# Packing of the first normalisation weights with the first x slice, per-slice start-up interleaving, and staged first-layer normalisation

A Trainium2 kernel in Tile, reviewed for correctness before it was run.

## The reference

~~~python
import jax, jax.numpy as jnp
from jax import lax
import numpy as np
D_MODEL = 1024
BATCH = 1
SEQ = 256
DEPTH = 2
D_MIX = 2 * D_MODEL
ATTN_HEAD_DIM = 128
N_ATTN_HEADS = D_MODEL // ATTN_HEAD_DIM
D_ATTN = N_ATTN_HEADS * ATTN_HEAD_DIM
MOBA_BLOCK = 256
MOBA_TOPK = 3
Q_BLOCK = 128
SSD_HEAD_DIM = 64
D_SSD = D_MIX - D_ATTN
N_SSD_HEADS = D_SSD // SSD_HEAD_DIM
SSD_GROUPS = 2
SSD_STATE = 128
SSD_CONV = 4
SSD_CHUNK = 256
D_CONV_CH = D_SSD + 2 * SSD_GROUPS * SSD_STATE
D_IN_PROJ = 4 * D_ATTN + D_SSD + D_CONV_CH + N_SSD_HEADS
SEQ_ALIGN = 256
EPS = 1e-6
kernel_name = "hymba_moba_ssd_hybrid"
def rms_norm(x, w):
    xf = x.astype(jnp.float32)
    y = xf * lax.rsqrt(jnp.mean(xf * xf, axis=-1, keepdims=True) + EPS)
    return (y * w.astype(jnp.float32)).astype(x.dtype)
def alibi_slopes():
    h = jnp.arange(1, N_ATTN_HEADS + 1, dtype=jnp.float32)
    return jnp.exp2(-8.0 * h / N_ATTN_HEADS)
def moba_attention(q, k, v):
    b, s, h, dh = q.shape
    nb = s // MOBA_BLOCK
    nqc = s // Q_BLOCK
    n_sel = min(MOBA_TOPK, nb)
    scale = dh ** -0.5
    slopes = alibi_slopes()
    qh = q.transpose(0, 2, 1, 3)
    kblk = k.transpose(0, 2, 1, 3).reshape(b, h, nb, MOBA_BLOCK, dh)
    vblk = v.transpose(0, 2, 1, 3).reshape(b, h, nb, MOBA_BLOCK, dh)
    k_mean = jnp.mean(kblk.astype(jnp.float32), axis=3)
    gate = jnp.einsum('bhsd,bhnd->bhsn', qh.astype(jnp.float32), k_mean)
    q_blk = jnp.arange(s) // MOBA_BLOCK
    past = jnp.arange(nb)[None, :] < q_blk[:, None]
    gate = jnp.where(past, gate, -jnp.inf)
    _, sel = lax.top_k(gate, n_sel)
    q_c = qh.reshape(b, h, nqc, Q_BLOCK, dh).transpose(0, 2, 1, 3, 4).reshape(b * nqc, h, Q_BLOCK, dh)
    sel_c = sel.reshape(b, h, nqc, Q_BLOCK, n_sel).transpose(0, 2, 1, 3, 4).reshape(b * nqc, h, Q_BLOCK, n_sel)
    b_id = jnp.repeat(jnp.arange(b), nqc)
    c_id = jnp.tile(jnp.arange(nqc), b)
    head_ix = jnp.arange(h)[:, None, None]
    key_off = jnp.arange(MOBA_BLOCK)
    def one_block(args):
        qc, selc, bi, ci = args
        kb = lax.dynamic_index_in_dim(kblk, bi, 0, keepdims=False)
        vb = lax.dynamic_index_in_dim(vblk, bi, 0, keepdims=False)
        t = ci * Q_BLOCK + jnp.arange(Q_BLOCK)
        own = (ci * Q_BLOCK) // MOBA_BLOCK
        k_sel = kb[head_ix, selc]
        v_sel = vb[head_ix, selc]
        s_sel = jnp.einsum('hqd,hqkcd->hqkc', qc, k_sel, preferred_element_type=jnp.float32) * scale
        pos_sel = selc[..., None] * MOBA_BLOCK + key_off
        s_sel = s_sel - slopes[:, None, None, None] * (t[None, :, None, None] - pos_sel).astype(jnp.float32)
        valid = jnp.arange(n_sel)[None, :] < (t // MOBA_BLOCK)[:, None]
        s_sel = jnp.where(valid[None, :, :, None], s_sel, -jnp.inf)
        k_own = lax.dynamic_index_in_dim(kb, own, 1, keepdims=False)
        v_own = lax.dynamic_index_in_dim(vb, own, 1, keepdims=False)
        s_own = jnp.einsum('hqd,hcd->hqc', qc, k_own, preferred_element_type=jnp.float32) * scale
        dist = t[:, None] - (own * MOBA_BLOCK + key_off)[None, :]
        s_own = s_own - slopes[:, None, None] * dist.astype(jnp.float32)[None]
        s_own = jnp.where((dist >= 0)[None], s_own, -jnp.inf)
        scores = jnp.concatenate([s_sel.reshape(h, Q_BLOCK, n_sel * MOBA_BLOCK), s_own], axis=-1)
        p = jax.nn.softmax(scores, axis=-1).astype(v.dtype)
        p_sel = p[..., :n_sel * MOBA_BLOCK].reshape(h, Q_BLOCK, n_sel, MOBA_BLOCK)
        p_own = p[..., n_sel * MOBA_BLOCK:]
        return (jnp.einsum('hqkc,hqkcd->hqd', p_sel, v_sel)
                + jnp.einsum('hqc,hcd->hqd', p_own, v_own))
    out = lax.map(one_block, (q_c, sel_c, b_id, c_id))
    return out.reshape(b, nqc, h, Q_BLOCK, dh).transpose(0, 1, 3, 2, 4).reshape(b, s, h * dh)
def causal_depthwise_conv(u, w, bias):
    out = lax.conv_general_dilated(u, w[:, None, :], window_strides=(1,),
                                   padding=[(SSD_CONV - 1, 0)],
                                   dimension_numbers=('NWC', 'WIO', 'NWC'),
                                   feature_group_count=u.shape[-1])
    return out + bias
def ssd_scan(xs, bm, cm, dt, a_log, d_skip):
    b, s = xs.shape[:2]
    nc = s // SSD_CHUNK
    hg = N_SSD_HEADS // SSD_GROUPS
    a = -jnp.exp(a_log.astype(jnp.float32)).reshape(SSD_GROUPS, hg)
    x = xs.reshape(b, nc, SSD_CHUNK, SSD_GROUPS, hg, SSD_HEAD_DIM)
    bc = bm.reshape(b, nc, SSD_CHUNK, SSD_GROUPS, SSD_STATE)
    cc = cm.reshape(b, nc, SSD_CHUNK, SSD_GROUPS, SSD_STATE)
    dtc = dt.reshape(b, nc, SSD_CHUNK, SSD_GROUPS, hg)
    xdt = x * dtc[..., None]
    a_cs = jnp.cumsum((dtc * a).transpose(0, 1, 3, 4, 2), axis=-1)
    causal = jnp.tril(jnp.ones((SSD_CHUNK, SSD_CHUNK), dtype=bool))
    decay = jnp.exp(jnp.where(causal, a_cs[..., :, None] - a_cs[..., None, :], -jnp.inf))
    cb = jnp.einsum('bclgn,bcsgn->bcgls', cc, bc)
    y_diag = jnp.einsum('bcgls,bcghls,bcsghp->bclghp', cb, decay, xdt)
    decay_states = jnp.exp(a_cs[..., -1:] - a_cs)
    states = jnp.einsum('bclgn,bcghl,bclghp->bcghpn', bc, decay_states, xdt)
    chunk_decay = jnp.exp(a_cs[..., -1])
    def step(carry, inp):
        st, dec = inp
        return carry * dec[..., None, None] + st, carry
    init = jnp.zeros((b, SSD_GROUPS, hg, SSD_HEAD_DIM, SSD_STATE), jnp.float32)
    _, prev = lax.scan(step, init, (jnp.moveaxis(states, 1, 0), jnp.moveaxis(chunk_decay, 1, 0)))
    prev = jnp.moveaxis(prev, 0, 1)
    y_off = jnp.einsum('bclgn,bcghpn,bcghl->bclghp', cc, prev, jnp.exp(a_cs))
    y = y_diag + y_off + x * d_skip.astype(jnp.float32).reshape(SSD_GROUPS, hg)[:, :, None]
    return y.reshape(b, s, N_SSD_HEADS * SSD_HEAD_DIM)
def hybrid_layer(x, ln_w, w_in, q_norm_w, k_norm_w, conv_w, conv_b, dt_bias, a_log, d_skip, ssd_norm_w, w_out):
    b, s, _ = x.shape
    h = rms_norm(x, ln_w)
    proj = h @ w_in
    cuts = [D_ATTN, 2 * D_ATTN, 3 * D_ATTN, 4 * D_ATTN, 4 * D_ATTN + D_SSD, 4 * D_ATTN + D_SSD + D_CONV_CH]
    q, k, v, g_attn, z, xbc, dt_raw = jnp.split(proj, cuts, axis=-1)
    q = rms_norm(q.reshape(b, s, N_ATTN_HEADS, ATTN_HEAD_DIM), q_norm_w)
    k = rms_norm(k.reshape(b, s, N_ATTN_HEADS, ATTN_HEAD_DIM), k_norm_w)
    v = v.reshape(b, s, N_ATTN_HEADS, ATTN_HEAD_DIM)
    attn = moba_attention(q, k, v) * jax.nn.silu(g_attn)
    xbc = jax.nn.silu(causal_depthwise_conv(xbc, conv_w, conv_b)).astype(jnp.float32)
    xs, bm, cm = jnp.split(xbc, [D_SSD, D_SSD + SSD_GROUPS * SSD_STATE], axis=-1)
    dt = jax.nn.softplus(dt_raw.astype(jnp.float32) + dt_bias.astype(jnp.float32))
    y = ssd_scan(xs.reshape(b, s, N_SSD_HEADS, SSD_HEAD_DIM),
                 bm.reshape(b, s, SSD_GROUPS, SSD_STATE),
                 cm.reshape(b, s, SSD_GROUPS, SSD_STATE), dt, a_log, d_skip)
    y = y * jax.nn.silu(z.astype(jnp.float32))
    y = rms_norm(y.reshape(b, s, SSD_GROUPS, D_SSD // SSD_GROUPS),
                 ssd_norm_w.reshape(SSD_GROUPS, D_SSD // SSD_GROUPS)).reshape(b, s, D_SSD).astype(x.dtype)
    mixed = jnp.concatenate([attn, y], axis=-1)
    return x + mixed @ w_out
def setup_inputs(seed: int = 0) -> dict:
    key = jax.random.key(seed)
    ks = jax.random.split(key, 13)
    f32 = jnp.float32
    x = jax.random.normal(ks[0], (BATCH, SEQ, D_MODEL), f32)
    ln_w = 1.0 + 0.01 * jax.random.normal(ks[1], (DEPTH, D_MODEL), f32)
    w_in = jax.random.normal(ks[2], (DEPTH, D_MODEL, D_IN_PROJ), f32) * D_MODEL ** -0.5
    q_norm_w = 1.0 + 0.01 * jax.random.normal(ks[3], (DEPTH, ATTN_HEAD_DIM), f32)
    k_norm_w = 1.0 + 0.01 * jax.random.normal(ks[4], (DEPTH, ATTN_HEAD_DIM), f32)
    conv_w = jax.random.normal(ks[5], (DEPTH, SSD_CONV, D_CONV_CH), f32) * SSD_CONV ** -0.5
    conv_b = 0.01 * jax.random.normal(ks[6], (DEPTH, D_CONV_CH), f32)
    dt0 = jnp.exp(jax.random.uniform(ks[7], (DEPTH, N_SSD_HEADS), f32,
                                     minval=float(np.log(1e-3)), maxval=float(np.log(1e-1))))
    dt_bias = dt0 + jnp.log(-jnp.expm1(-dt0))
    a_log = jnp.log(jax.random.uniform(ks[8], (DEPTH, N_SSD_HEADS), f32, minval=1.0, maxval=16.0))
    d_skip = 1.0 + 0.01 * jax.random.normal(ks[9], (DEPTH, N_SSD_HEADS), f32)
    ssd_norm_w = 1.0 + 0.01 * jax.random.normal(ks[10], (DEPTH, D_SSD), f32)
    w_out = jax.random.normal(ks[11], (DEPTH, D_MIX, D_MODEL), f32) * D_MIX ** -0.5
    return {"x": x, "ln_w": ln_w, "w_in": w_in, "q_norm_w": q_norm_w, "k_norm_w": k_norm_w,
            "conv_w": conv_w, "conv_b": conv_b, "dt_bias": dt_bias, "a_log": a_log,
            "d_skip": d_skip, "ssd_norm_w": ssd_norm_w, "w_out": w_out}
def reference(x, ln_w, w_in, q_norm_w, k_norm_w, conv_w, conv_b, dt_bias, a_log, d_skip, ssd_norm_w, w_out):
    s = x.shape[1]
    pad = (-s) % SEQ_ALIGN
    h = jnp.pad(x, ((0, 0), (0, pad), (0, 0)))
    for i in range(DEPTH):
        h = hybrid_layer(h, ln_w[i], w_in[i], q_norm_w[i], k_norm_w[i], conv_w[i], conv_b[i],
                         dt_bias[i], a_log[i], d_skip[i], ssd_norm_w[i], w_out[i])
    return h[:, :s]
_drawn_inputs = setup_inputs
def setup_inputs(seed=0):
    import zlib
    import numpy as np
    out = dict(_drawn_inputs(seed))
    spreads = {}
    factors = {'ln_w': 4.343,
     'q_norm_w': 8.0,
     'k_norm_w': 8.0,
     'conv_b': 4.821,
     'd_skip': 8.0,
     'ssd_norm_w': 6.874}
    for name, (base, spread) in spreads.items():
        noise = np.random.default_rng([zlib.crc32(name.encode()), seed]).standard_normal(out[name].shape)
        drawn = base * np.exp(spread * noise) if base else spread * noise
        out[name] = __import__('jax').numpy.asarray(drawn.astype(out[name].dtype))
    for name, factor in factors.items():
        out[name] = (out[name] * factor).astype(out[name].dtype)
    return out
~~~

## The kernel before

This version passed the check below.

~~~python
from contextlib import ExitStack
import numpy as np
import concourse.bass as bass
import concourse.tile as tile
from concourse import mybir
from concourse._compat import with_exitstack
F32 = mybir.dt.float32
F32R = mybir.dt.float32r
AF = mybir.ActivationFunctionType
ALU = mybir.AluOpType
AX = mybir.AxisListType
P = 128
S = 256
D = 1024
KT = D // P
NL = 2
NH = 8
NS = 16
NG = 2
EPS = 1e-6
NEG = -1.0e36
C_QN, C_KN, C_CW, C_CB, C_SW, C_DS, C_LN, C_DTB, C_AL = 0, 1, 2, 50, 62, 70, 78, 86, 102
NPAR = 118
V_W = (348, 348, 344)
CHUNKS = [("v%d" % i, 0, 8, V_W[i]) for i in range(3)]
CHUNKS += [(n, 0, 8, 512) for n in ("q0", "k0", "q1", "k1", "x2", "x0", "x1", "g0", "g1", "z0", "z1")]
CHUNKS += [("oa%d" % i, 0, 8, 512) for i in range(2)]
CHUNKS += [("ob%d" % i, 8, 2, 512) for i in range(2)]
CHUNKS += [("oc%d" % i, 10, 6, 512) for i in range(2)]
KR = 2
KS = 2
NB = 8
NX = P * KT * S
def w_size():
    return NL * sum(P * k * w for _, _, k, w in CHUNKS)
class Weights:
    def __init__(self, nc, raw_pool, wh_pool, wl_pool, w):
        self.nc, self.w = nc, w
        self.raw_pool, self.wh_pool, self.wl_pool = raw_pool, wh_pool, wl_pool
        self.loads, self.subs, self.index = [], [], {}
        off = NX
        for l in range(NL):
            for name, _, kt, wd in CHUNKS:
                self.index[(l, name)] = len(self.subs)
                for r in range(kt // KR):
                    for s in range(KR // KS):
                        self.subs.append((len(self.loads), s, wd))
                    self.loads.append((off, wd))
                    off += P * KR * wd
        self.nload = 0
        self.raw = {}
        self.parts = {}
        self.done = [False] * len(self.subs)
        self.freed = 0
        self.prepped = 0
    def load(self, upto):
        while self.nload <= min(upto, len(self.loads) - 1):
            off, wd = self.loads[self.nload]
            n = KR * wd
            t = self.raw_pool.tile([P, KR, 512], F32, tag="raw", name=f"raw{self.nload}")
            src = self.w[off:off + P * n].rearrange("(p k n) -> p k n", p=P, k=KR)
            for ks in self.steps(self.nload):
                self.nc.sync.dma_start(t[:, ks, :wd], src[:, ks, :])
            self.raw[self.nload] = t
            self.nload += 1
    @staticmethod
    def steps(i):
        return [slice(k, k + 1) for k in range(KR)] if i == 0 else [slice(0, KR)]
    def pump(self, upto=None):
        nc = self.nc
        upto = len(self.subs) if upto is None else upto
        while self.prepped < upto and self.prepped - self.freed < NB:
            i = self.prepped
            li, s, wd = self.subs[i]
            self.load(li + RAWB - 1)
            src = self.raw[li]
            h = self.wh_pool.tile([P, KS, 512], F32R, tag="wh", name=f"wh{i}")
            lo = self.wl_pool.tile([P, KS, 512], F32R, tag="wl", name=f"wl{i}")
            for ks in self.steps(i):
                nc.scalar.copy(h[:, ks, :wd], src[:, ks, :wd])
                nc.vector.tensor_tensor(lo[:, ks, :wd], src[:, ks, :wd],
                                        h[:, ks, :wd].bitcast(F32), ALU.subtract)
            self.parts[i] = (h, lo)
            if s == KR // KS - 1:
                del self.raw[li]
            self.prepped += 1
    def free(self, i):
        self.done[i] = True
        while self.freed < len(self.subs) and self.done[self.freed]:
            self.parts.pop(self.freed, None)
            self.freed += 1
RAWB = 4
WARM = 10
URGENT = 400
@with_exitstack
def hybrid_kernel(ctx: ExitStack, tc: tile.TileContext, x, par, w, out):
    nc = tc.nc
    act, dve, pool, pe = nc.scalar, nc.vector, nc.gpsimd, nc.tensor
    const = ctx.enter_context(tc.tile_pool(name="const", bufs=1))
    keep = ctx.enter_context(tc.tile_pool(name="keep", bufs=1))
    tmp = ctx.enter_context(tc.tile_pool(name="tmp", bufs=2))
    small = ctx.enter_context(tc.tile_pool(name="small", bufs=4))
    raw_pool = ctx.enter_context(tc.tile_pool(name="raw_pool", bufs=RAWB))
    wh_pool = ctx.enter_context(tc.tile_pool(name="wh_pool", bufs=NB))
    wl_pool = ctx.enter_context(tc.tile_pool(name="wl_pool", bufs=NB))
    dram = ctx.enter_context(tc.tile_pool(name="dram", bufs=2, space=bass.MemoryType.DRAM))
    ps_p = ctx.enter_context(tc.tile_pool(name="ps_p", bufs=4, space=bass.MemoryType.PSUM))
    ps_s = ctx.enter_context(tc.tile_pool(name="ps_s", bufs=4, space=bass.MemoryType.PSUM))
    def bank(name):
        return ps_s.tile([P, 512], F32, tag="ps_s", name=name)
    ws = Weights(nc, raw_pool, wh_pool, wl_pool, w)
    x_sb = [keep.tile([P, D], F32, tag=f"x{t}", name=f"x{t}") for t in range(2)]
    par_sb = const.tile([P, NL * NPAR], F32, name="par_sb")
    xT = keep.tile([P, KT, S], F32, tag="aT", name="xT")
    xsrc = w[0:NX].rearrange("(p k n) -> p k n", p=P, k=KT)
    nc.scalar.dma_start(xT[:, 0:1, :], xsrc[:, 0:1, :])
    nc.scalar.dma_start(par_sb[:, C_LN:C_LN + KT], par[:, C_LN:C_LN + KT])
    nc.scalar.dma_start(xT[:, 1:2, :], xsrc[:, 1:2, :])
    for s in range(KT // KS):
        ks = slice(s * KS, (s + 1) * KS)
        if s:
            nc.sync.dma_start(xT[:, ks, :], xsrc[:, ks, :])
        ws.load(s)
    ones = const.tile([P, P], F32, name="ones")
    dve.memset(ones, 1.0)
    table = const.tile([P, 1], F32, name="table")
    act.activation(table, ones[:, 0:1], AF.Tanh)
    warm = ps_s.tile([P, 512], F32, tag="ps_s", name="warm")
    for i in range(WARM):
        pe.matmul(warm[:, 0:P], ones, ones, start=(i == 0), stop=(i == WARM - 1))
    io = tmp.tile([P, 512], F32, tag="th", name="io")
    pool.iota(io, pattern=[[1, 512]], base=-256, channel_multiplier=-1,
              allow_small_or_imprecise_dtypes=True)
    ident = const.tile([P, P], F32, name="ident")
    dve.tensor_scalar(ident, io[:, 256:384], 0.0, None, ALU.is_equal)
    tri = const.tile([P, 384], F32, name="tri")
    dve.tensor_scalar(tri, io[:, 128:512], 0.0, None, ALU.is_ge)
    base = const.tile([P, 384], F32, name="base")
    dve.tensor_scalar(base[:, 0:128], io[:, 256:384], 0.0, NEG, ALU.is_gt, ALU.mult)
    dve.tensor_scalar(base[:, 128:384], io[:, 128:384], 0.0, NEG, ALU.is_gt, ALU.mult)
    dve.tensor_tensor(base[:, 0:128], base[:, 0:128], io[:, 256:384], ALU.add)
    dve.tensor_tensor(base[:, 128:384], base[:, 128:384], io[:, 128:384], ALU.add)
    mhalf = const.tile([P, 8], F32, name="mhalf")
    dve.memset(mhalf, -0.5)
    def rpow(o, i):
        n = i.shape[-1]
        pool.tensor_tensor(o, i, mhalf[:, :n], ALU.pow)
    def split(h, l, src):
        act.copy(h, src)
        dve.tensor_tensor(l, src, h.bitcast(F32), ALU.subtract)
    tasks = []
    now = [0]
    def resume(g):
        d = next(g, None)
        if d is not None:
            tasks.append((now[0] + d, g))
    def tick():
        now[0] += 1
        due = [z for z in tasks if z[0] <= now[0]]
        tasks[:] = [z for z in tasks if z[0] > now[0]]
        for _, g in due:
            resume(g)
    def drain():
        while tasks:
            tick()
    def mm_tokens(L, name, ts, lh, ll, pss, start, stop, last, cols=None):
        i0 = ws.index[(L, name)]
        k0, kt, wd = next((k, n, c) for nm, k, n, c in CHUNKS if nm == name)
        cs = slice(*cols) if cols else slice(0, wd)
        for s in range(kt // KS):
            ws.pump()
            wh, wl = ws.parts[i0 + s]
            for t, ps in zip(ts, pss):
                tl = slice(t * P, (t + 1) * P)
                for kk in range(KS):
                    kl = k0 % KT + s * KS + kk
                    first = start and s == 0 and kk == 0
                    final = stop and s * KS + kk == kt - 1
                    pe.matmul(ps[:, cs], lh[:, kl, tl], wh[:, kk, cs], start=first, stop=False)
                    pe.matmul(ps[:, cs], ll[:, kl, tl], wh[:, kk, cs], start=False, stop=False)
                    pe.matmul(ps[:, cs], lh[:, kl, tl], wl[:, kk, cs], start=False, stop=final)
            if last:
                ws.free(i0 + s)
            tick()
    def mm_pair(L, name, pr, lh, ll, ps, last):
        i0 = ws.index[(L, name)]
        for s in range(KT // KS):
            ws.pump()
            wh, wl = ws.parts[i0 + s]
            for kk in range(KS):
                k = s * KS + kk
                for c in range(2):
                    o = ps[:, c * S:(c + 1) * S]
                    cs = slice((pr * 2 + c) * P, (pr * 2 + c + 1) * P)
                    pe.matmul(o, wh[:, kk, cs], lh[:, k, :], start=(k == 0 and c == 0), stop=False)
                    pe.matmul(o, wh[:, kk, cs], ll[:, k, :], start=False, stop=False)
                    pe.matmul(o, wl[:, kk, cs], lh[:, k, :], start=False,
                              stop=(k == KT - 1 and c == 1))
            if last:
                ws.free(i0 + s)
            tick()
    def urgent():
        return tc.high_priority(offset=URGENT)
    def pre_norm(L, t, hT, lT, ms, wait):
        xs = x_sb[t]
        with urgent():
            me = small.tile([P, 1], F32, tag="me", name="me")
            dve.scalar_tensor_tensor(me, ms[:, 0:1], EPS, ms[:, 1:2], ALU.add, ALU.add)
            rs = small.tile([P, 1], F32, tag="rs", name="rs")
            rpow(rs, me)
            hn = tmp.tile([P, D], F32, tag="sq", name="hn", bufs=1)
            for half in range(2):
                cs = slice(half * 512, (half + 1) * 512)
                if half == 0:
                    dve.tensor_scalar(hn[:, cs], xs[:, cs], rs, None, ALU.mult)
                else:
                    act.activation(hn[:, cs], xs[:, cs], AF.Copy, scale=rs)
        yield wait
        hw = []
        with urgent():
            for half in range(2):
                tp = bank("tp")
                for j in range(4):
                    k = half * 4 + j
                    pe.transpose(tp[:, j * P:(j + 1) * P], hn[:, k * P:(k + 1) * P], ident)
                c0 = L * NPAR + C_LN + half * 4
                hw.append(tmp.tile([P, 4, P], F32, tag="xd", name="hw"))
                dve.tensor_tensor(hw[half], tp.rearrange("p (j n) -> p j n", j=4),
                                  par_sb[:, c0:c0 + 4].unsqueeze(2).to_broadcast([P, 4, P]),
                                  ALU.mult)
        with urgent():
            for half in range(2):
                o = (slice(None), slice(half * 4, half * 4 + 4), slice(t * P, (t + 1) * P))
                act.copy(hT[o], hw[half])
            for half in range(2):
                o = (slice(None), slice(half * 4, half * 4 + 4), slice(t * P, (t + 1) * P))
                dve.tensor_tensor(lT[o], hw[half], hT[o].bitcast(F32), ALU.subtract)
    def first_tokens(s, hr, lr):
        for k in range(s * KS, (s + 1) * KS):
            ln = par_sb[:, C_LN + k:C_LN + k + 1]
            act.activation(hr[:, k, :], xT[:, k, :], AF.Copy, scale=ln)
            dve.scalar_tensor_tensor(lr[:, k, :], xT[:, k, :], ln, hr[:, k, :].bitcast(F32),
                                     ALU.mult, ALU.subtract)
    def first_scale(rs):
        for t in range(2):
            ms = small.tile([P, 2], F32, tag="ms", name=f"ms{t}")
            for j in range(2):
                square_sum(t, j, ms)
            me = small.tile([P, 1], F32, tag="me", name="me")
            dve.scalar_tensor_tensor(me, ms[:, 0:1], EPS, ms[:, 1:2], ALU.add, ALU.add)
            rpow(rs[:, t:t + 1], me)
    def first_norm(rs, hT, lT):
        dg = tmp.tile([P, S], F32, tag="sr", name="dg0", bufs=1)
        for t in range(2):
            tl = slice(t * P, (t + 1) * P)
            dve.tensor_scalar(dg[:, tl], ident, rs[:, t:t + 1], None, ALU.mult)
        yield 2
        rg = bank("rg0")
        for t in range(2):
            tl = slice(t * P, (t + 1) * P)
            pe.matmul(rg[:, tl], ones, dg[:, tl], start=True, stop=True)
        for half in range(2):
            ks = slice(half * 4, half * 4 + 4)
            for k in range(half * 4, half * 4 + 4):
                dve.scalar_tensor_tensor(xT[:, k, :], xT[:, k, :], par_sb[:, C_LN + k:C_LN + k + 1],
                                         rg[:, 0:S], ALU.mult, ALU.mult)
            split(hT[:, ks, :], lT[:, ks, :], xT[:, ks, :])
    def square_sum(t, j, ms):
        with urgent():
            junk = tmp.tile([P, 512], F32, tag="th", name="junk")
            act.activation(junk, x_sb[t][:, j * 512:(j + 1) * 512], AF.Square, scale=1.0 / 32.0,
                           accum_out=ms[:, j:j + 1])
    def qk_post(L, ps, c, t, dst, col, a, b):
        sq = tmp.tile([P, 512], F32, tag="th", name="qsq")
        ss = small.tile([P, 4], F32, tag="ss", name="ss")
        for j in range(4):
            js = slice(j * P, (j + 1) * P)
            act.activation(sq[:, js], ps[:, js], AF.Square, accum_out=ss[:, j:j + 1])
        se = small.tile([P, 4], F32, tag="se", name="se")
        dve.tensor_scalar(se, ss, a, b, ALU.mult, ALU.add)
        rr = small.tile([P, 4], F32, tag="rr", name="rr")
        rpow(rr, se)
        qn = tmp.tile([P, 512], F32, tag="cv", name="qn")
        dve.tensor_tensor(qn.rearrange("p (h d) -> p h d", h=4),
                          ps.rearrange("p (h d) -> p h d", h=4),
                          rr.unsqueeze(2).to_broadcast([P, 4, P]), ALU.mult)
        yield 4
        tp = bank("qtp")
        for j in range(4):
            pe.transpose(tp[:, j * P:(j + 1) * P], qn[:, j * P:(j + 1) * P], ident)
        act.activation(dst[:, 4 * c:4 * c + 4, t * P:(t + 1) * P],
                       tp.rearrange("p (h n) -> p h n", h=4), AF.Copy,
                       scale=par_sb[:, L * NPAR + col:L * NPAR + col + 1])
    def attn_head(h, qT, kT, v_sb, aT, wait):
        yield wait
        sp = bank("sp")
        pe.matmul(sp[:, 0:128], qT[:, h, 0:128], kT[:, h, 0:128], start=True, stop=True)
        pe.matmul(sp[:, 128:384], qT[:, h, 128:256], kT[:, h, :], start=True, stop=True)
        sc = tmp.tile([P, 384], F32, tag="sc", name="sc")
        dve.scalar_tensor_tensor(sc, base, 2.0 ** -(h + 1), sp[:, 0:384], ALU.mult, ALU.add)
        mx = small.tile([P, 2], F32, tag="mx", name="mx")
        dve.tensor_reduce(mx[:, 0:1], sc[:, 0:128], AX.X, ALU.max, negate=True)
        dve.tensor_reduce(mx[:, 1:2], sc[:, 128:384], AX.X, ALU.max, negate=True)
        sm = small.tile([P, 2], F32, tag="sm", name="sm")
        act.activation(sc[:, 0:128], sc[:, 0:128], AF.Exp, bias=mx[:, 0:1], accum_out=sm[:, 0:1])
        act.activation(sc[:, 128:384], sc[:, 128:384], AF.Exp, bias=mx[:, 1:2],
                       accum_out=sm[:, 1:2])
        ri = small.tile([P, 2], F32, tag="ri", name="ri")
        dve.reciprocal(ri, sm)
        dve.tensor_scalar(sc[:, 0:128], sc[:, 0:128], ri[:, 0:1], None, ALU.mult)
        dve.tensor_scalar(sc[:, 128:384], sc[:, 128:384], ri[:, 1:2], None, ALU.mult)
        yield 7
        pp = bank("pp")
        for j in range(3):
            pe.transpose(pp[:, j * P:(j + 1) * P], sc[:, j * P:(j + 1) * P], ident)
        pT = tmp.tile([P, 384], F32, tag="pT", name="pT")
        act.copy(pT, pp[:, 0:384])
        yield 2
        po = bank("po")
        hs = slice(h * P, (h + 1) * P)
        pe.matmul(po[:, 0:256], v_sb[:, 0, hs], pT[:, 0:256], start=True, stop=False)
        pe.matmul(po[:, 128:256], v_sb[:, 1, hs], pT[:, 256:384], start=False, stop=True)
        act.copy(aT[:, h, :], po[:, 0:256])
    def decay(L, dtr, dt, dth, ac, nac, cb):
        pc = L * NPAR
        def sm_tile(name):
            return small.tile([P, 2, NS], F32, tag=name, name=name, bufs=1)
        ab, e1, zd, z2, pl, da = (sm_tile(n) for n in ("ab", "e1", "zd", "z2", "pl", "da"))
        act.activation(ab, dtr, AF.Abs)
        act.activation(e1, ab, AF.Exp, scale=-1.0)
        dve.tensor_scalar(zd, e1, 2.0, None, ALU.add)
        dve.reciprocal(zd, zd)
        dve.tensor_tensor(zd, zd, e1, ALU.mult)
        dve.tensor_tensor(z2, zd, zd, ALU.mult)
        dve.tensor_scalar(pl, z2, 1.0 / 17.0, None, ALU.mult)
        for i in range(7, 0, -1):
            dve.scalar_tensor_tensor(pl, pl, 1.0 / (2 * i + 1), z2, ALU.add, ALU.mult)
        dve.scalar_tensor_tensor(pl, pl, 1.0, zd, ALU.add, ALU.mult)
        dve.tensor_scalar(pl, pl, 2.0, None, ALU.mult)
        dve.scalar_tensor_tensor(dt, dtr, 0.0, pl, ALU.max, ALU.add)
        ea = small.tile([P, NS], F32, tag="ea", name="ea", bufs=1)
        act.activation(ea, par_sb[:, pc + C_AL:pc + C_AL + NS], AF.Exp)
        dve.tensor_tensor(da, dt, ea.unsqueeze(1).to_broadcast([P, 2, NS]), ALU.mult)
        dve.tensor_scalar(dth, dt, 0.5, None, ALU.mult)
        yield 6
        cp = bank("cp")
        pe.matmul(cp[:NS, 0:256], da[:, 0, :], tri[:, 128:384], start=True, stop=False)
        pe.matmul(cp[:NS, 128:256], da[:, 1, :], tri[:, 128:256], start=False, stop=True)
        cT = small.tile([NS, S], F32, tag="cT", name="cT", bufs=1)
        dve.tensor_copy(cT, cp[:NS, 0:256])
        cd = dram.tile([NS * S], F32, tag="cd", name=f"cd{L}")
        nc.sync.dma_start(cd.rearrange("(h s) -> h s", h=NS), cT)
        for g in range(NG):
            src = cd[g * 8 * S:(g + 1) * 8 * S].unsqueeze(0).broadcast_to([P, 8 * S])
            nc.sync.dma_start(cb[g].rearrange("p h s -> p (h s)"), src)
        yield 1
        cq = bank("cq")
        for t in range(2):
            pe.transpose(cq[:, t * NS:(t + 1) * NS], cT[:, t * P:(t + 1) * P], ident[:NS, :NS])
        dve.tensor_copy(ac, cq[:, 0:NS])
        dve.tensor_scalar(nac, cq[:, NS:2 * NS], -1.0, None, ALU.mult)
    def conv(L, ps, pr, dst):
        pc = L * NPAR
        rw = tmp.tile([P, 2, S + 3], F32, tag="rw", name="rw")
        dve.memset(rw[:, :, 0:3], 0.0)
        act.copy(rw[:, :, 3:S + 3], ps.rearrange("p (c n) -> p c n", c=2))
        cv = tmp.tile([P, 2, S], F32, tag="cv", name="cv")
        for c in range(2):
            ct = 2 * pr + c
            def cw(k):
                o = pc + C_CW + k * 12 + ct
                return par_sb[:, o:o + 1]
            act.activation(cv[:, c, :], ps[:, c * S:(c + 1) * S], AF.Identity,
                           bias=par_sb[:, pc + C_CB + ct:pc + C_CB + ct + 1], scale=cw(3))
            for k in range(3):
                dve.scalar_tensor_tensor(cv[:, c, :], rw[:, c, k:k + S], cw(k), cv[:, c, :],
                                         ALU.mult, ALU.add)
        th = tmp.tile([P, 2, S], F32, tag="th", name="th")
        act.activation(th, cv, AF.Tanh, scale=0.5)
        dve.scalar_tensor_tensor(dst, th, 1.0, cv, ALU.add, ALU.mult)
    def cb_mask(bc, g, cm):
        yield 4
        bp = bank("bp")
        pe.matmul(bp[:, 0:256], bc[:, g, 0:128], bc[:, 2 + g, :], start=True, stop=True)
        pe.matmul(bp[:, 256:384], bc[:, g, 128:256], bc[:, 2 + g, 128:256], start=True, stop=True)
        dve.scalar_tensor_tensor(cm[:, 0:256], bp[:, 0:256], 0.25, tri[:, 128:384],
                                 ALU.mult, ALU.mult)
        dve.scalar_tensor_tensor(cm[:, 256:384], bp[:, 256:384], 0.25, tri[:, 128:256],
                                 ALU.mult, ALU.mult)
    def ssd_quarter(L, pr, x2, dth, ac, nac, cb, cm, dsh):
        g, q = pr // 2, pr % 2
        e_lo = cb[g][:, 4 * q:4 * q + 4, :]
        e_hi = keep.tile([P, 4, P], F32, tag="ehi", name=f"ehi{pr}_{L}", bufs=2)
        for j in range(4):
            h = 4 * pr + j
            act.activation(e_hi[:, j, :], e_lo[:, j, 128:256], AF.Relu, bias=nac[:, h:h + 1])
            dve.tensor_scalar(e_lo[:, j, :], e_lo[:, j, :], ac[:, h:h + 1], 0.0,
                              ALU.subtract, ALU.max)
        act.activation(e_hi, e_hi, AF.Exp, scale=-1.0)
        act.activation(e_lo, e_lo, AF.Exp, scale=-1.0)
        dve.tensor_tensor(e_hi, e_hi, cm[:, 256:384].unsqueeze(1).to_broadcast([P, 4, P]), ALU.mult)
        dve.tensor_tensor(e_lo, e_lo, cm[:, 0:256].unsqueeze(1).to_broadcast([P, 4, S]), ALU.mult)
        yield 4
        tp = bank("xtp")
        xd = tmp.tile([P, 2, 256], F32, tag="xd", name="xd")
        for t in range(2):
            for j in range(2):
                pe.transpose(tp[:, (2 * t + j) * P:(2 * t + j + 1) * P],
                             x2[:, 2 * pr + j, t * P:(t + 1) * P], ident)
        for t in range(2):
            dve.tensor_tensor(
                xd[:, t, :].rearrange("p (h d) -> p h d", h=4),
                tp[:, t * 256:(t + 1) * 256].rearrange("p (h d) -> p h d", h=4),
                dth[:, t, pr * 4:(pr + 1) * 4].unsqueeze(2).to_broadcast([P, 4, 64]), ALU.mult)
        yield 4
        yp = bank("yp")
        for i in range(2):
            for hi in range(2):
                for r in range(2):
                    j = 2 * i + r
                    xs = slice(j * 64, (j + 1) * 64)
                    o = slice(r * 64, (r + 1) * 64)
                    c0 = i * S + hi * P
                    pe.matmul(yp[o, c0:(i + 1) * S], xd[:, hi, xs],
                              e_hi[:, j, :] if hi else e_lo[:, j, :],
                              start=(hi == 0), stop=(hi == 1))
        for i in range(2):
            ct = 2 * pr + i
            dve.scalar_tensor_tensor(x2[:, ct, :], x2[:, ct, :], dsh[:, ct:ct + 1],
                                     yp[:, i * S:(i + 1) * S], ALU.mult, ALU.add)
    def silu2(ps):
        th = tmp.tile([P, 512], F32, tag="th", name="thz")
        act.activation(th, ps, AF.Tanh, scale=0.5)
        g2 = tmp.tile([P, 512], F32, tag="cv", name="g2z")
        dve.scalar_tensor_tensor(g2, th, 1.0, ps, ALU.add, ALU.mult)
        return g2.rearrange("p (c n) -> p c n", c=2)
    def group_norm(L, g, y, sh, sl):
        pc = L * NPAR
        gs = slice(4 * g, 4 * g + 4)
        sq = tmp.tile([P, 4, S], F32, tag="sq", name="ysq", bufs=1)
        act.activation(sq, y[:, gs, :], AF.Square)
        sr = tmp.tile([P, S], F32, tag="sr", name="sr", bufs=1)
        dve.tensor_reduce(sr, sq.rearrange("p c n -> p n c"), AX.X, ALU.add)
        yield 3
        np_ = bank("np")
        for t in range(2):
            pe.matmul(np_[:, t:t + 1], sr[:, t * P:(t + 1) * P], ones[:, 0:1],
                      start=True, stop=True)
        nv = small.tile([P, 2], F32, tag="nv", name="nv")
        dve.tensor_scalar(nv, np_[:, 0:2], 1.0 / 512.0, 4.0 * EPS, ALU.mult, ALU.add)
        rn = small.tile([P, 2], F32, tag="rn", name="rn")
        rpow(rn, nv)
        dg = tmp.tile([P, S], F32, tag="sr", name="dg", bufs=1)
        for t in range(2):
            ts = slice(t * P, (t + 1) * P)
            dve.tensor_scalar(dg[:, ts], ident, rn[:, t:t + 1], None, ALU.mult)
        yield 2
        rg = bank("rg")
        for t in range(2):
            ts = slice(t * P, (t + 1) * P)
            pe.matmul(rg[:, ts], ones, dg[:, ts], start=True, stop=True)
        for c in range(4):
            ct = 4 * g + c
            dve.scalar_tensor_tensor(y[:, ct, :], y[:, ct, :],
                                     par_sb[:, pc + C_SW + ct:pc + C_SW + ct + 1], rg[:, 0:256],
                                     ALU.mult, ALU.mult)
            if c % 2:
                split(sh[:, ct - 1:ct + 1, :], sl[:, ct - 1:ct + 1, :], y[:, ct - 1:ct + 1, :])
    hT = lT = None
    msum = [None, None]
    for L in range(NL):
        pc = L * NPAR
        if L == 0:
            hT = keep.tile([P, KT, S], F32R, tag="hT", name=f"hT{L}")
            lT = keep.tile([P, KT, S], F32R, tag="lT", name=f"lT{L}")
            hv = keep.tile([P, KT, S], F32R, tag="qT", name="hr")
            lv = keep.tile([P, KT, S], F32R, tag="kT", name="lr")
            with tc.manual_schedule(engines={mybir.EngineType.Activation, mybir.EngineType.DVE,
                                             mybir.EngineType.SP}):
                for s in range(KT // KS):
                    first_tokens(s, hv, lv)
                    ws.pump(s + 1)
                for t in range(2):
                    nc.sync.dma_start(x_sb[t], x[t * P:(t + 1) * P, :])
                nc.sync.dma_start(par_sb[:, 0:C_LN], par[:, 0:C_LN])
                nc.sync.dma_start(par_sb[:, C_LN + KT:], par[:, C_LN + KT:])
            rs0 = small.tile([P, 2], F32, tag="rs0", name="rs0", bufs=1)
            first_scale(rs0)
        else:
            hv, lv = hT, lT
            resume(pre_norm(L, 1, hT, lT, msum[1], 4))
        v_sb = keep.tile([P, 2, D], F32, tag="v", name=f"v{L}")
        cb = [keep.tile([P, 8, S], F32, tag=f"cb{g}", name=f"cb{g}_{L}") for g in range(NG)]
        def sm_tile(name):
            return small.tile([P, 2, NS], F32, tag=name, name=name, bufs=1)
        dtr, dt, dth = (sm_tile(n) for n in ("dtr", "dt", "dth"))
        ac, nac = (small.tile([P, NS], F32, tag=n, name=n, bufs=1) for n in ("ac", "nac"))
        def qk(nm, c):
            pss = [ps_p.tile([P, 512], F32, tag="ps_p", name=f"{nm}{c}{t}") for t in range(2)]
            mm_tokens(L, f"{nm}{c}", (0, 1), hT, lT, pss, True, True, True)
            for t in range(2):
                if nm == "q":
                    resume(qk_post(L, pss[t], c, t, qT, C_QN, 1.0, P * EPS))
                else:
                    resume(qk_post(L, pss[t], c, t, kT, C_KN, 1.0 / P, EPS))
        def v_post(c, t, ps):
            c0 = 348 * c
            n = min(348, D - c0)
            b = par_sb[:, pc + C_DTB:pc + C_DTB + NS]
            if L == 0:
                act.activation(v_sb[:, t, c0:c0 + n], ps[:, :n], AF.Copy, scale=rs0[:, t:t + 1])
            else:
                act.copy(v_sb[:, t, c0:c0 + n], ps[:, :n])
            if c == 2 and L == 0:
                dve.scalar_tensor_tensor(dtr[:, t, :], ps[:, n:n + NS], rs0[:, t:t + 1], b,
                                         ALU.mult, ALU.add)
            elif c == 2:
                dve.tensor_tensor(dtr[:, t, :], ps[:, n:n + NS], b, ALU.add)
        for cs, ts in (((0,), (0, 1)), ((1,), (0, 1)), ((2,), (0, 1))) if L == 0 else (
                ((0, 1), (0,)), ((0, 1), (1,)), ((2,), (0, 1))):
            for c in cs:
                pss = [ps_p.tile([P, 512], F32, tag="ps_p", name=f"v{c}{t}") for t in ts]
                mm_tokens(L, f"v{c}", ts, hv, lv, pss, True, True, ts[-1] == 1)
                if L == 0 and c == 0:
                    resume(first_norm(rs0, hT, lT))
                for t, ps in zip(ts, pss):
                    v_post(c, t, ps)
            if L > 0 and ts == (0,):
                region.__exit__(None, None, None)
        resume(decay(L, dtr, dt, dth, ac, nac, cb))
        qT = keep.tile([P, NH, S], F32, tag="qT", name=f"qT{L}")
        kT = keep.tile([P, NH, S], F32, tag="kT", name=f"kT{L}")
        qk("q", 0)
        qk("k", 0)
        aT = keep.tile([P, NH, S], F32, tag="aT", name=f"aT{L}")
        for h in range(4):
            resume(attn_head(h, qT, kT, v_sb, aT, 5 + 4 * h))
        qk("q", 1)
        qk("k", 1)
        for h in range(4, 8):
            resume(attn_head(h, qT, kT, v_sb, aT, 6 + 4 * (h - 4)))
        x2 = keep.tile([P, 8, S], F32, tag="x2", name=f"x2_{L}")
        bc = keep.tile([P, 4, S], F32, tag="bc", name=f"bc{L}")
        cms = []
        for pr in (4, 5, 0, 1, 2, 3):
            ps = ps_p.tile([P, 512], F32, tag="ps_p", name=f"xb{pr}")
            mm_pair(L, f"x{pr // 2}", pr % 2, hT, lT, ps, pr % 2 == 1)
            if pr >= 4:
                conv(L, ps, pr, bc[:, 2 * pr - 8:2 * pr - 6, :])
                if pr == 5:
                    for g in range(NG):
                        cms.append(tmp.tile([P, 384], F32, tag="cm", name=f"cm{g}"))
                        resume(cb_mask(bc, g, cms[g]))
                    dsh = small.tile([P, 8], F32, tag="dsh", name="dsh", bufs=1)
                    dve.tensor_scalar(dsh, par_sb[:, pc + C_DS:pc + C_DS + 8], 0.5, None, ALU.mult)
            else:
                conv(L, ps, pr, x2[:, 2 * pr:2 * pr + 2, :])
                resume(ssd_quarter(L, pr, x2, dth, ac, nac, cb, cms[pr // 2], dsh))
        ah = keep.tile([P, 8, S], F32R, tag="qT", name=f"ah{L}")
        al = keep.tile([P, 8, S], F32R, tag="kT", name=f"al{L}")
        for pr in range(4):
            ps = ps_p.tile([P, 512], F32, tag="ps_p", name=f"g{pr}")
            mm_pair(L, f"g{pr // 2}", pr % 2, hT, lT, ps, pr % 2 == 1)
            hs = slice(2 * pr, 2 * pr + 2)
            dve.scalar_tensor_tensor(aT[:, hs, :], silu2(ps), 0.5, aT[:, hs, :],
                                     ALU.mult, ALU.mult)
            split(ah[:, hs, :], al[:, hs, :], aT[:, hs, :])
        sh = keep.tile([P, 8, S], F32R, tag="cb0", name=f"sh{L}")
        sl = keep.tile([P, 8, S], F32R, tag="cb1", name=f"sl{L}")
        for pr in range(4):
            ps = ps_p.tile([P, 512], F32, tag="ps_p", name=f"z{pr}")
            mm_pair(L, f"z{pr // 2}", pr % 2, hT, lT, ps, pr % 2 == 1)
            ys = x2[:, 2 * pr:2 * pr + 2, :]
            dve.tensor_tensor(ys, ys, silu2(ps), ALU.mult)
            if pr % 2 == 1:
                resume(group_norm(L, pr // 2, x2, sh, sl))
        po = {}
        def mm_out(name, t, j, lh, ll, start, stop):
            for i, (c, ps) in enumerate(po[t, j]):
                mm_tokens(L, name, (t,), lh, ll, (ps,), start, stop,
                          t == 1 and i == len(po[t, j]) - 1, c)
        for j in range(2):
            for t in range(2):
                po[t, j] = [((0, 512), ps_p.tile([P, 512], F32, tag="ps_p", name=f"o{t}{j}"))]
                if L == NL - 1 and t == j == 1:
                    po[t, j] = [((0, 256), po[t, j][0][1]), ((256, 512), bank("o11b"))]
                mm_out(f"oa{j}", t, j, ah, al, True, False)
        drain()
        for j in range(2):
            for t in range(2):
                mm_out(f"ob{j}", t, j, sh, sl, False, False)
        region = tc.manual_schedule(engines={mybir.EngineType.PE})
        for t in range(2):
            msum[t] = small.tile([P, 2], F32, tag="ms", name=f"ms{t}")
            if t == 1:
                region.__enter__()
            for j in range(2):
                for i, ((a, b), ps) in enumerate(po[t, j]):
                    mm_tokens(L, f"oc{j}", (t,), sh, sl, (ps,), False, True,
                              t == 1 and b == 512, (a, b))
                    cs = slice(j * 512 + a, j * 512 + b)
                    xs = x_sb[t][:, cs]
                    with urgent():
                        dve.tensor_tensor(xs, xs, ps[:, a:b], ALU.add)
                    if L == NL - 1:
                        nc.sync.dma_start(out[t * P:(t + 1) * P, cs], xs)
                if L < NL - 1:
                    square_sum(t, j, msum[t])
            if t == 0 and L < NL - 1:
                hT = keep.tile([P, KT, S], F32R, tag="hT", name=f"hT{L + 1}")
                lT = keep.tile([P, KT, S], F32R, tag="lT", name=f"lT{L + 1}")
                resume(pre_norm(L + 1, 0, hT, lT, msum[0], 3))
        drain()
        if L == NL - 1:
            region.__exit__(None, None, None)
def layout(inputs):
    f = {n: np.asarray(a) for n, a in inputs.items()}
    cuts = {"q": 0, "k": 1024, "v": 2048, "g": 3072, "z": 4096, "x": 5120}
    ws, ps = [f["x"].reshape(S, KT, P).transpose(2, 1, 0).reshape(-1)], []
    for l in range(NL):
        wi, wo = f["w_in"][l], f["w_out"][l]
        vd = np.concatenate([wi[:, 2048:3072], wi[:, 6656:6672]], axis=1)
        for name, k0, kt, wd in CHUNKS:
            i = int(name[-1])
            if name[0] == "o":
                src = wo[k0 * P:(k0 + kt) * P, i * 512:(i + 1) * 512]
            elif name[0] == "v":
                src = vd[:, i * 348:i * 348 + wd]
            else:
                c0 = cuts[name[0]] + i * 512
                src = wi[:, c0:c0 + wd]
            ws.append(src.reshape(kt // KR, KR, P, wd).transpose(0, 2, 1, 3).reshape(-1))
        cols = [f["q_norm_w"][l][:, None], f["k_norm_w"][l][:, None]]
        cols += [f["conv_w"][l][k].reshape(12, P).T for k in range(4)]
        cols += [f["conv_b"][l].reshape(12, P).T, f["ssd_norm_w"][l].reshape(8, P).T,
                 np.repeat(f["d_skip"][l], 64).reshape(8, P).T, f["ln_w"][l].reshape(8, P).T,
                 np.broadcast_to(f["dt_bias"][l], (P, NS)), np.broadcast_to(f["a_log"][l], (P, NS))]
        ps.append(np.concatenate(cols, axis=1))
    return {"x": f["x"].reshape(S, D), "par": np.concatenate(ps, axis=1),
            "w": np.concatenate(ws)}
_INS = ["x", "par", "w"]
_OUTS = [((S, D), "float32")]
def kernel(**inputs):
    import numpy as _np
    import concourse.bacc as _bacc
    import concourse.tile as _tile
    from concourse import mybir as _mybir
    from concourse.bass_utils import run_bass_kernel_spmd as _run
    nc = _bacc.Bacc("TRN2", target_bir_lowering=False, num_devices=1)
    arrays, args = {}, []
    laid = layout(inputs)
    for name in _INS:
        a = _np.ascontiguousarray(laid[name])
        arrays[f"in_{name}_dram"] = a
        args.append(nc.dram_tensor(f"in_{name}_dram", a.shape, _mybir.dt.from_np(a.dtype), kind="ExternalInput").ap())
    for i, (shape, dtype) in enumerate(_OUTS):
        dt = _mybir.dt.from_np(_np.dtype(dtype))
        args.append(nc.dram_tensor(f"out_{i}_dram", shape, dt, kind="ExternalOutput").ap())
    with _tile.TileContext(nc, schedule_with_timeline_sim=True) as tc:
        hybrid_kernel(tc, *args)
    r = _run(nc, [arrays], core_ids=[0])
    got = tuple(r.results[0][f"out_{i}_dram"] for i in range(len(_OUTS)))
    return got[0].reshape(1, S, D)
~~~

## The change

The change shortens the start of layer 0. The first-layer norm weights and the first 128-channel slice of the transposed input are packed side by side in DRAM, so one transfer into a small tile `xl` delivers both, and the parameter table arrives later in one DMA. Token preparation is interleaved with weight preparation slice by slice through a `before` hook in `pump`. The normalised operands for the q and k projections are then produced two slices at a time over successive ticks, while the v projections keep TensorE busy, and the warm-up grows to 14 matmuls.

~~~diff
--- before.py
+++ after.py
@@ -29,9 +29,9 @@
 CHUNKS += [("oc%d" % i, 10, 6, 512) for i in range(2)]
 KR = 2
 KS = 2
 NB = 8
-NX = P * KT * S
+NX = P * KT * (S + 1)
 def w_size():
     return NL * sum(P * k * w for _, _, k, w in CHUNKS)
 class Weights:
     def __init__(self, nc, raw_pool, wh_pool, wl_pool, w):
@@ -65,9 +65,9 @@
             self.nload += 1
     @staticmethod
     def steps(i):
         return [slice(k, k + 1) for k in range(KR)] if i == 0 else [slice(0, KR)]
-    def pump(self, upto=None):
+    def pump(self, upto=None, before=None):
         nc = self.nc
         upto = len(self.subs) if upto is None else upto
         while self.prepped < upto and self.prepped - self.freed < NB:
             i = self.prepped
@@ -76,8 +76,10 @@
             src = self.raw[li]
             h = self.wh_pool.tile([P, KS, 512], F32R, tag="wh", name=f"wh{i}")
             lo = self.wl_pool.tile([P, KS, 512], F32R, tag="wl", name=f"wl{i}")
             for ks in self.steps(i):
+                if before:
+                    before(ks)
                 nc.scalar.copy(h[:, ks, :wd], src[:, ks, :wd])
                 nc.vector.tensor_tensor(lo[:, ks, :wd], src[:, ks, :wd],
                                         h[:, ks, :wd].bitcast(F32), ALU.subtract)
             self.parts[i] = (h, lo)
@@ -89,9 +91,9 @@
         while self.freed < len(self.subs) and self.done[self.freed]:
             self.parts.pop(self.freed, None)
             self.freed += 1
 RAWB = 4
-WARM = 10
+WARM = 14
 URGENT = 400
 @with_exitstack
 def hybrid_kernel(ctx: ExitStack, tc: tile.TileContext, x, par, w, out):
     nc = tc.nc
@@ -111,16 +113,17 @@
     ws = Weights(nc, raw_pool, wh_pool, wl_pool, w)
     x_sb = [keep.tile([P, D], F32, tag=f"x{t}", name=f"x{t}") for t in range(2)]
     par_sb = const.tile([P, NL * NPAR], F32, name="par_sb")
     xT = keep.tile([P, KT, S], F32, tag="aT", name="xT")
-    xsrc = w[0:NX].rearrange("(p k n) -> p k n", p=P, k=KT)
-    nc.scalar.dma_start(xT[:, 0:1, :], xsrc[:, 0:1, :])
-    nc.scalar.dma_start(par_sb[:, C_LN:C_LN + KT], par[:, C_LN:C_LN + KT])
-    nc.scalar.dma_start(xT[:, 1:2, :], xsrc[:, 1:2, :])
+    xl = tmp.tile([P, KT + S], F32, tag="sq", name="xl", bufs=1)
+    n0 = P * (KT + S)
+    nc.scalar.dma_start(xl, w[0:n0].rearrange("(p n) -> p n", p=P))
+    xsrc = w[n0:NX].rearrange("(p k n) -> p k n", p=P, k=KT - 1)
+    nc.scalar.dma_start(xT[:, 1:2, :], xsrc[:, 0:1, :])
     for s in range(KT // KS):
         ks = slice(s * KS, (s + 1) * KS)
         if s:
-            nc.sync.dma_start(xT[:, ks, :], xsrc[:, ks, :])
+            nc.sync.dma_start(xT[:, ks, :], xsrc[:, ks.start - 1:ks.stop - 1, :])
         ws.load(s)
     ones = const.tile([P, P], F32, name="ones")
     dve.memset(ones, 1.0)
     table = const.tile([P, 1], F32, name="table")
@@ -234,14 +237,15 @@
                 act.copy(hT[o], hw[half])
             for half in range(2):
                 o = (slice(None), slice(half * 4, half * 4 + 4), slice(t * P, (t + 1) * P))
                 dve.tensor_tensor(lT[o], hw[half], hT[o].bitcast(F32), ALU.subtract)
-    def first_tokens(s, hr, lr):
-        for k in range(s * KS, (s + 1) * KS):
-            ln = par_sb[:, C_LN + k:C_LN + k + 1]
-            act.activation(hr[:, k, :], xT[:, k, :], AF.Copy, scale=ln)
-            dve.scalar_tensor_tensor(lr[:, k, :], xT[:, k, :], ln, hr[:, k, :].bitcast(F32),
-                                     ALU.mult, ALU.subtract)
+    def first_x(k):
+        return xT[:, k, :] if k else xl[:, KT:KT + S]
+    def first_tokens(ks, hr, lr):
+        for k in range(ks.start, ks.stop):
+            act.activation(hr[:, k, :], first_x(k), AF.Copy, scale=xl[:, k:k + 1])
+            dve.scalar_tensor_tensor(lr[:, k, :], first_x(k), xl[:, k:k + 1],
+                                     hr[:, k, :].bitcast(F32), ALU.mult, ALU.subtract)
     def first_scale(rs):
         for t in range(2):
             ms = small.tile([P, 2], F32, tag="ms", name=f"ms{t}")
             for j in range(2):
@@ -253,19 +257,20 @@
         dg = tmp.tile([P, S], F32, tag="sr", name="dg0", bufs=1)
         for t in range(2):
             tl = slice(t * P, (t + 1) * P)
             dve.tensor_scalar(dg[:, tl], ident, rs[:, t:t + 1], None, ALU.mult)
-        yield 2
+        yield 3
         rg = bank("rg0")
         for t in range(2):
             tl = slice(t * P, (t + 1) * P)
             pe.matmul(rg[:, tl], ones, dg[:, tl], start=True, stop=True)
-        for half in range(2):
-            ks = slice(half * 4, half * 4 + 4)
-            for k in range(half * 4, half * 4 + 4):
-                dve.scalar_tensor_tensor(xT[:, k, :], xT[:, k, :], par_sb[:, C_LN + k:C_LN + k + 1],
-                                         rg[:, 0:S], ALU.mult, ALU.mult)
+        for s in range(KT // KS):
+            ks = slice(s * KS, (s + 1) * KS)
+            for k in range(s * KS, (s + 1) * KS):
+                dve.scalar_tensor_tensor(xT[:, k, :], first_x(k), xl[:, k:k + 1], rg[:, 0:S],
+                                         ALU.mult, ALU.mult)
             split(hT[:, ks, :], lT[:, ks, :], xT[:, ks, :])
+            yield 1
     def square_sum(t, j, ms):
         with urgent():
             junk = tmp.tile([P, 512], F32, tag="th", name="junk")
             act.activation(junk, x_sb[t][:, j * 512:(j + 1) * 512], AF.Square, scale=1.0 / 32.0,
@@ -477,14 +482,13 @@
             lv = keep.tile([P, KT, S], F32R, tag="kT", name="lr")
             with tc.manual_schedule(engines={mybir.EngineType.Activation, mybir.EngineType.DVE,
                                              mybir.EngineType.SP}):
                 for s in range(KT // KS):
-                    first_tokens(s, hv, lv)
-                    ws.pump(s + 1)
+                    ws.pump(s + 1, lambda ks: first_tokens(
+                        slice(s * KS + ks.start, s * KS + ks.stop), hv, lv))
                 for t in range(2):
                     nc.sync.dma_start(x_sb[t], x[t * P:(t + 1) * P, :])
-                nc.sync.dma_start(par_sb[:, 0:C_LN], par[:, 0:C_LN])
-                nc.sync.dma_start(par_sb[:, C_LN + KT:], par[:, C_LN + KT:])
+                nc.sync.dma_start(par_sb, par)
             rs0 = small.tile([P, 2], F32, tag="rs0", name="rs0", bufs=1)
             first_scale(rs0)
         else:
             hv, lv = hT, lT
@@ -615,9 +619,11 @@
             region.__exit__(None, None, None)
 def layout(inputs):
     f = {n: np.asarray(a) for n, a in inputs.items()}
     cuts = {"q": 0, "k": 1024, "v": 2048, "g": 3072, "z": 4096, "x": 5120}
-    ws, ps = [f["x"].reshape(S, KT, P).transpose(2, 1, 0).reshape(-1)], []
+    xt = f["x"].reshape(S, KT, P).transpose(2, 1, 0)
+    first = np.concatenate([f["ln_w"][0].reshape(KT, P).T, xt[:, 0, :]], axis=1)
+    ws, ps = [first.reshape(-1), xt[:, 1:, :].reshape(-1)], []
     for l in range(NL):
         wi, wo = f["w_in"][l], f["w_out"][l]
         vd = np.concatenate([wi[:, 2048:3072], wi[:, 6656:6672]], axis=1)
         for name, k0, kt, wd in CHUNKS:
~~~

## The check

The check is the build for the chip, then a run in the instruction-level simulator with its race detector on. The run must end, and the outputs must be finite and agree with the reference within bounds. The ways it can end:

A. it passes
B. a data race: two accesses to the same memory (SBUF, PSUM or DRAM) that nothing orders, a PSUM bank conflict among them
C. a semaphore race: a wait that different increments can meet, or an increment or clear that is not ordered with a wait and can change what the wait sees
D. deadlock or hang: instructions wait on each other for ever, whether the build finds the cycle, the simulator stops, or the run times out
E. NaN or inf turns up in an output or on the way
F. wrong values: finite, but they differ from the reference by more than the check allows
G. a read of memory that was never written or still holds another tile's data, or an access out of bounds
H. the build refuses the kernel: no space, an operand or instruction that the hardware rules do not allow, or a check of the builder such as low-precision accumulation
I. the chip stops the program with an error

## The review, before the run

**Packed DRAM layout.** `n0 = P * (KT + S)` is 128·264 = 33792. The remaining seven slices hold 128·7·256 = 229376 floats, and the sum is 263168. `NX = P * KT * (S + 1)` is 128·8·257 = 263168, so the weight offsets still begin where `layout` places the first weight chunk.

On the host, `first` is [128, 8] of `ln_w[0]` followed by [128, 256] of `xt[:, 0, :]`, flattened row by row. This matches `"(p n) -> p n"`. `xt[:, 1:, :]` matches `"(p k n) -> p k n"` with `k=KT - 1`. `xT[:, 1:2]` takes source index 0, and later pairs take `ks.start - 1:ks.stop - 1`, so each of slices 1 to 7 is loaded once.

**Slice 0 of xT.** No DMA writes `xT[:, 0, :]` any more. Every read of raw slice 0 goes through `first_x(0)`, which is `xl[:, KT:KT + S]`. In `first_norm`, `xT[:, 0, :]` is written by `scalar_tensor_tensor` before `split` reads `xT[:, 0:2, :]`. No unwritten bytes are read.

**Slot of xl.** It uses tag `sq` with `bufs=1`, shared with `ysq` and `hn`. The slot is sized to the largest tile of the tag, so the smaller first tile does not shrink it and no space is added. The next `sq` tile in code order is `ysq` in layer 0's `group_norm`, after the first two z projections. The last read of `xl` is in the fourth stage of `first_norm`, far earlier. The reuse is ordered by the release, and no later reader of `xl` can block it.

**Staged first_norm.** This place deserves the least trust, because q0 must not be traced before all of `hT` and `lT` is written.
- The v0 projection makes four ticks, so the generator starts at `now` = 4.
- `yield 3` resumes it at 7, inside v1. The four stages then run at ticks 7, 8, 9 and 10, and the generator ends at 11.
- v2 finishes at tick 12 and `qk("q", 0)` follows, so every slice is written first.

The bank `rg0` lives from tick 7 to 10. `decay` is resumed only after v2 and allocates its first bank six ticks later, so no other `ps_s` bank is requested meanwhile. `xT` shares tag `aT` with the attention output, which is first written after q0 and k0. `dg0` is consumed at tick 7, before `group_norm` needs tag `sr`.

**The pump hook.** In each start-up trip `prepped` equals `s`, and `upto` is `s + 1`, so exactly one sub-chunk is prepared. Sub-chunk 0 has steps (0,1) and (1,2); the others have (0,2). The hook therefore covers k = 0, 1, then 2–3, 4–5 and 6–7. The lambda reads `s` late, but it is called within the same trip, so the value is right. Later calls pass no hook.

**Manual region.** ACT runs `hr` then `h` per step, and DVE runs `lr` then `lo`. These need only DMAs queued earlier and, on DVE, ACT's earlier writes of `hr` and `h`. raw4 on SP waits for raw0's ACT and DVE readers, and neither engine needs raw4 during the four start-up sub-chunks. `x_sb` and `par_sb` queue behind raw6, whose slot is freed the same way. No cycle is found.

**par_sb.** Nothing reads it before the single full load in code order. The first later readers include `v_post` (`C_DTB`), and layer 1 still finds its `C_LN` columns in the table.

**Operand rules.** `xl[:, k:k+1]` is a [P, 1] fp32 scalar, the same form as the earlier parameter column. All SBUF operands start at partition 0. The staged multiply takes only `rg` from PSUM.

**PSUM and warm-up.** `WARM = 14` only lengthens one accumulation group, with start on the first matmul and stop on the last. Its result is never read.

**Numerics.** The products and the hi/lo split are the same per element as before; only grouping and time change.

Chances: A 94%, B 1%, C 0.5%, D 1.5%, E 0.3%, F 1%, G 0.7%, H 0.8%, I 0.2%.

Forecast: A.

## The result

The version passed the check. It also gave the right result on a Trainium2 chip.

## Why

The run settles that the whole version passes this check. No run leaves out a part of the change, so the reasons below come from the code, and every slip named was not run.

**Offsets in `w`.** `n0 = P * (KT + S)` is 33792 and the seven remaining slices hold 229376 floats. Their sum, 263168, equals `NX = P * KT * (S + 1)`, where `Weights` begins with `off = NX`. On the host, `first` holds eight `ln_w[0]` columns and then 256 tokens per partition, as the view `"(p n) -> p n"` expects.

With the old `NX`, every weight read would start 1024 floats early, and `xsrc` could not be shaped with `k=KT - 1`. Not run.

**Raw slice 0.** In SBUF its transposed form is loaded only into `xl[:, KT:KT + S]`, because no DMA writes `xT[:, 0, :]` any more. `first_x(k)` sends both users, `first_tokens` and `first_norm`, to `xl` when `k` is 0. `first_norm` writes `xT[:, 0, :]` from `first_x(0)` before `split(hT[:, ks, :], lT[:, ks, :], xT[:, ks, :])` reads it.

Leaving `xT[:, k, :]` as the source in either user would have read bytes never written. Not run.

**Stages against the q projection.** The builder orders a read after those writes that stand before it in code order, so all of `hT` and `lT` must be traced before `qk("q", 0)` reads them.
- v0, v1 and v2 tick four times each and end at 4, 8 and 12.
- `first_norm` starts at 4, and `yield 3` brings it back at 7.
- With `yield 1` the four stages are traced at 7, 8, 9 and 10, ahead of q0.

q0 reads slices 6 and 7 only after tick 15, so there are five ticks to spare. With `yield 3` between stages they would fall at 7, 10, 13 and 16, and q0's last matmuls would be traced before slices 6 and 7 were written. Not run.

**Raw x before it is overwritten.** `first_norm` overwrites `xT` in place for k from 1 to 7. `first_tokens` read those slices earlier in code order, in the start-up region, so the tracked write-after-read dependency holds the overwrite back. The v projections read `hv` and `lv`, not `xT`.

**Slot of `xl`.** It shares tag `sq`, `bufs=1`, with `ysq` and `hn`. Its last read is in the stage at tick 10. The next tile of the tag is `ysq`, written in `group_norm` after two z projections. No reader of `xl` stands behind that write, so the slot can be released.

**The hook and the manual region.** In start-up trip `s`, `prepped` equals `s` and `upto` is `s + 1`, so one sub-chunk is prepared. The lambda is called inside the same trip, so its late-bound `s` is right. The steps cover k = 0, 1, 2–3, 4–5 and 6–7.

ACT runs the `hr` writes and then the `h` copy. DVE runs the `lr` writes and then the `lo` subtraction, and each needs ACT only at an earlier place. Trips 1 to 3 queue raw4, raw5 and raw6 on SP. Each waits for readers of raw0, raw1 and raw2, which stand one trip earlier in code order, and no engine in the region needs raw4 or later. There is no cycle.

**Parameters.** `nc.sync.dma_start(par_sb, par)` is the only write of `par_sb`. Every layer-0 use of the first norm weights now reads `xl`. The first readers of `par_sb`, such as `C_DTB` in `v_post`, come later in code order. Layer 1 still finds its `C_LN` columns in the table.

The evidence does not show how much time the change saves, nor how the scheduler placed the freely ordered instructions.

## On a chip

A simulator pass alone leaves open whatever the simulator does not model of the silicon; whether that includes the rounding of the F32R copies and matmuls, on which the hi/lo split rests, is not shown. Here a chip run also gave the right result, which answers the question for that run. This rests on the stated chip run and the code; no timing on the chip is shown.

## The review in hindsight

The review was right. What decided it was the tick count under "Staged first_norm": "The four stages then run at ticks 7, 8, 9 and 10", set against "v2 finishes at tick 12 and `qk("q", 0)` follows". That turned the change most likely to fail, a generator split into stages, into an inequality that could be checked by hand.

The other new hazards were closed with numbers or lines too: 33792 + 229376 against `NX`, `first_x(0)` as the only path to raw slice 0, the next tile of tag `sq`, the late-bound `s`, and the queue raw4 to raw6 on SP.

Two steps could have gone further. The review did not say how much room there was: the last stage could have slipped to tick 15, since q0 reads slices 6 and 7 only after it. It also left unsaid that `first_norm` overwrites `xT` slices 1 to 7, which `first_tokens` read earlier in code order. Neither changes the forecast.

## What to carry to other kernels

When a producer is cut into stages that resume on a tick counter, count the tick of each stage and of the first read of the slices it writes, because the builder orders a read only after writes that precede it in code order. When data moves to a new packed home, list every reader of the old place and check that the sizes on host and device add up to the offset where the next data begins. When a temporary borrows a one-slot tag, find its last read and the next first write of that tag in code order.
